# A change to a kernel

A Trainium2 kernel in raw Bass. Each change is traced through the code before it is run; then its result is given, and at the end why.

## The inputs

From the reference program:

~~~python
D_MODEL = 2048
BATCH = 1
SEQ = 256
DEPTH = 1
DEC_BATCH = 8
DEC_SEQ = 8
PAST_LEN = 2048
PAGE_SIZE = 128
D_MIX = 2 * D_MODEL
D_SSM = D_MIX // 2
D_CONV = D_MIX - D_SSM
SSD_HEAD_DIM = 64
SSD_HEADS = D_SSM // SSD_HEAD_DIM
SSD_GROUPS = 4
SSD_REP = SSD_HEADS // SSD_GROUPS
SSD_STATE = 128
SSD_CONV_W = 4
SSD_CHUNK = 128
D_XBC = D_SSM + 2 * SSD_GROUPS * SSD_STATE
CONF_CONV_W = 31
D_FF = 4 * D_MODEL
Z_END = D_SSM
XBC_END = Z_END + D_XBC
DT_END = XBC_END + SSD_HEADS
N_IN = DT_END + 2 * D_CONV
EPS = 1e-6
kernel_name = "hymba_ssd_conformer_sandwich_decoder_step"
_drawn_inputs = setup_inputs
def setup_inputs(seed: int = 0) -> dict:
    key = jax.random.key(seed)
    ks = jax.random.split(key, 24)
    nrm = lambda k, s, sc: jax.random.normal(k, s, jnp.float32) * sc
    dt0 = jnp.exp(jax.random.uniform(ks[8], (DEPTH, SSD_HEADS), jnp.float32) * (math.log(0.1) - math.log(0.001)) + math.log(0.001))
    dt_bias = dt0 + jnp.log(-jnp.expm1(-dt0))
    a_log = jnp.log(jax.random.uniform(ks[9], (DEPTH, SSD_HEADS), jnp.float32, 1.0, 16.0))
    return {
        "x_prompt": nrm(ks[0], (BATCH, SEQ, D_MODEL), 1.0),
        "x_sample": nrm(ks[1], (DEC_BATCH, DEC_SEQ, D_MODEL), 1.0),
        "state_ssm": nrm(ks[2], (DEPTH, DEC_BATCH, SSD_HEADS, SSD_HEAD_DIM, SSD_STATE), 0.3),
        "state_ssd_conv": nrm(ks[3], (DEPTH, DEC_BATCH, SSD_CONV_W - 1, D_XBC), 1.0),
        "state_conformer_conv": nrm(ks[4], (DEPTH, DEC_BATCH, CONF_CONV_W - 1, D_CONV), 0.5),
        "w_in": nrm(ks[5], (DEPTH, D_MODEL, N_IN), D_MODEL ** -0.5),
        "ssd_conv_w": nrm(ks[6], (DEPTH, SSD_CONV_W, D_XBC), SSD_CONV_W ** -0.5),
        "ssd_conv_b": nrm(ks[7], (DEPTH, D_XBC), 0.02),
        "dt_bias": dt_bias,
        "a_log": a_log,
        "d_skip": 1.0 + nrm(ks[10], (DEPTH, SSD_HEADS), 0.1),
        "ssd_norm_w": 1.0 + nrm(ks[11], (DEPTH, D_SSM), 0.05),
        "conf_conv_w": nrm(ks[12], (DEPTH, CONF_CONV_W, D_CONV), CONF_CONV_W ** -0.5),
        "conf_conv_b": nrm(ks[13], (DEPTH, D_CONV), 0.02),
        "conf_norm_w": 1.0 + nrm(ks[14], (DEPTH, D_CONV), 0.05),
        "conf_norm_b": nrm(ks[15], (DEPTH, D_CONV), 0.02),
        "w_out": nrm(ks[16], (DEPTH, D_MIX, D_MODEL), D_MIX ** -0.5),
        "norm_pre_mix": 1.0 + nrm(ks[17], (DEPTH, D_MODEL), 0.05),
        "norm_post_mix": 1.0 + nrm(ks[18], (DEPTH, D_MODEL), 0.05),
        "norm_pre_mlp": 1.0 + nrm(ks[19], (DEPTH, D_MODEL), 0.05),
        "norm_post_mlp": 1.0 + nrm(ks[20], (DEPTH, D_MODEL), 0.05),
        "w_up": nrm(ks[21], (DEPTH, D_MODEL, D_FF), D_MODEL ** -0.5),
        "w_down": nrm(ks[22], (DEPTH, D_FF, D_MODEL), D_FF ** -0.5),
    }
def setup_inputs(seed=0):
    import zlib
    import numpy as np
    out = dict(_drawn_inputs(seed))
    spreads = {}
    factors = {'conf_conv_b': 3.335, 'conf_norm_b': 6.93}
    for name, (base, spread) in spreads.items():
        noise = np.random.default_rng([zlib.crc32(name.encode()), seed]).standard_normal(out[name].shape)
        drawn = base * np.exp(spread * noise) if base else spread * noise
        out[name] = __import__('jax').numpy.asarray(drawn.astype(out[name].dtype))
    for name, factor in factors.items():
        out[name] = (out[name] * factor).astype(out[name].dtype)
    return out
~~~

## The kernel

This version passes the check below. Parts that the changes do not touch are left out, as marked.

~~~python
from contextlib import ExitStack
import numpy as np
import concourse.bass as bass
from concourse import mybir
F32 = mybir.dt.float32
F32R = mybir.dt.float32r
BF16 = mybir.dt.bfloat16
ALU = mybir.AluOpType
ACT = mybir.ActivationFunctionType
ds = bass.ds
P = 128
D = 2048
NT = D // P
SEQ = 256
NB, DS = 8, 8
TOK = SEQ + NB * DS
HEADS, HD, GROUPS, STATE = 32, 64, 4, 128
D_XBC = D + 2 * GROUPS * STATE
NX = D_XBC // P
TAPS, XTAPS = 31, 4
HALO, XHALO = TAPS - 1, XTAPS - 1
# ... lines 22 to 27 left out
VLEN = PEXT + NB * SEXT
# ... lines 29 to 33 left out
R_CONV, R_CB, R_NW, R_NB, R_SSD, R_PREMIX, R_POSTMIX, R_PREMLP, R_POSTMLP, R_XW, R_XB, R_DSKIP = (
    1, 32, 33, 34, 35, 36, 37, 38, 39, 40, 44, 0)
NROW = 45
Q_DT, Q_GLU, Q_XBC, Q_Z, Q_WC, Q_WS, Q_MLP = 0, 1, 17, 29, 37, 45, 53
# ... lines 38 to 42 left out
class Steps:
    def __init__(self, sem):
        self.sem, self.at, self.made = sem, 0, 0
    def inc(self, ins):
        ins.then_inc(self.sem, 1)
        self.at = self.at + 1
        self.made += 1
        return self.at
    def enter(self, i, first, per):
        self.top, self.per, self.first = self.at, per, first
        self.at = (i - first) * per + self.top
        self.made = 0
    def leave(self, turns):
        assert self.made == self.per, (self.made, self.per)
        self.at = self.top + turns * self.per
def build(nc, x_prompt, x_sample, state_ssm, state_ssd_conv, state_conf, w_in, ssd_conv_w, ssd_conv_b,
# ... lines 59 to 61 left out
    with ExitStack() as ctx:
        def sem(name):
            return ctx.enter_context(nc.semaphore(name))
        slab = ctx.enter_context(nc.sbuf_tensor("slab", [P, 53200], F32, align_bytes=64))
        base = (int(nc.sbuf_base) - 53200 * 4)
        cursor = [0]
        def place(name, shape, dt=F32, at=None):
            size = int(np.prod(shape[1:])) * (2 if dt == BF16 else 4)
            size = -(-size // 32) * 8
            off = cursor[0] if at is None else at
            if at is None:
                cursor[0] += size
            assert off + size <= 53200, (name, off, size)
            return nc.alloc_sbuf_tensor_at(name, shape, dt, offset=base + 4 * off)
# ... lines 76 to 78 left out
        raw = place("raw", [P, 4, 4, 256])
        whi = place("whi", [P, 4, 4, 256], F32R)
        wlo = place("wlo", [P, 4, 4, 256], F32R)
        ar = cursor[0]
        cursor[0] += 22240
        vx = place("vx", [P, NT, VLEN], at=ar)
        xb = place("xb", [P, NX, TOK], at=ar + NT * VLEN)
# ... lines 86 to 89 left out
        sst = place("sst", [NB * XHALO, D_XBC], at=ar + 15360)
# ... lines 91 to 109 left out
        par = place("par", [P, NT, NROW])
        sw = place("sw", [P, NX, XTAPS + 1])
        ident = place("ident", [P, P])
# ... lines 113 to 125 left out
        sm = cursor[0]
        xs = place("xs", [P, NX, NB * XHALO])
        xe = place("xe", [P, 2, 2, XLEN])
        vst = place("vst", [P, 2, VNEW])
# ... lines 130 to 142 stand in the diff
        hb = place("hb", [HEADS, 3, TOK], BF16, at=ar + 18432 + 9 * TOK)
        wgt = place("wgt", [P, 2, TOK], at=sm)
        h0 = place("h0", [P, 2, NB, P], at=sm + 640)
        hout = place("hout", [P, NB, P], at=sm + 2688)
        ecb = place("ecb", [P, 192], at=sm + 3712)
# ... lines 148 to 151 left out
        sq2 = place("sq2", [P, 2, TOK], at=sm)
        acc2 = place("acc2", [P, 2, TOK], at=sm + 640)
        rh = place("rh", [P, 2, TOK], at=sm + 1280)
        hs = place("hs", [P, 2, TOK], at=sm + 1920)
        t4 = place("t4", [P, 4, TOK], at=sm + 2560)
# ... lines 157 to 166 stand in the diff
        par_in, cst_in, sst_in, dcol_in = sem("par_in"), sem("cst_in"), sem("sst_in"), sem("dcol_in")
        consts = sem("consts")
        x_trans, x_copied, t1_done = sem("x_trans"), sem("x_copied"), sem("t1_done")
        par_trans, par_done = sem("par_trans"), sem("par_done")
        rms_root, diag_done, rb_mm, rb_done = sem("rms_root"), sem("diag_done"), sem("rb_mm"), sem("rb_done")
        cst_trans, cst_done, sst_trans, sst_done = (
            sem("cst_trans"), sem("cst_done"), sem("sst_trans"), sem("sst_done"))
        xt_stored, halo_zero = sem("xt_stored"), sem("halo_zero")
# ... lines 175 to 181 stand in the diff
            sem("mean_mm"), sem("mean_done"), sem("cent_done"), sem("sq_ready"), sem("sq_used"),
            sem("var_root"), sem("cn_done"), sem("silu_done"))
        bt_ready, bt_trans, btok_ready, bm_ready, cb_done = (
            sem("bt_ready"), sem("bt_trans"), sem("btok_ready"), sem("bm_ready"), sem("cb_done"))
        xst_ready, xtile_trans, xd_ready, seg_done, exp_done, mixw_done = (
            sem("xst_ready"), sem("xtile_trans"), sem("xd_ready"), sem("seg_done"), sem("exp_done"),
            sem("mixw_done"))
        h0_in = [sem("h0_in0"), sem("h0_in1")]
        h0_trans, h0t_ready, pstart_done, hts_ready = (
            sem("h0_trans"), sem("h0t_ready"), sem("pstart_done"), sem("hts_ready"))
        selt_ready = sem("selt_ready")
        ecb_mm, ecb_ready, st_done, hnew_done, pst_done, y_done, y_read, g_done = (
            sem("ecb_mm"), sem("ecb_ready"), sem("st_done"), sem("hnew_done"), sem("pst_done"),
            sem("y_done"), sem("y_read"), sem("g_done"))
        hout_out, pst_out = sem("hout_out"), sem("pst_out")
        gss_done, gn_mm, gn_root, gn_done = sem("gss_done"), sem("gn_mm"), sem("gn_root"), sem("gn_done")
        xr_in, acc_done, rms_mm, root2, rb2_done, t4_done, x1_done = (
            sem("xr_in"), sem("acc_done"), sem("rms_mm"), sem("root2"), sem("rb2_done"), sem("t4_done"),
            sem("x1_done"))
        rh_done, hs_done, hhi_done, hid_ready = sem("rh_done"), sem("hs_done"), sem("hhi_done"), sem("hid_ready")
        ot_trans, ot_copied, y_out, old_rows = sem("ot_trans"), sem("ot_copied"), sem("y_out"), sem("old_rows")
# ... lines 203 to 211 left out
        def v_sample1(t, lo, hi):
            return vx[:, t, PEXT:VLEN].rearrange("p (b j) -> p b j", b=NB)[:, :, lo:hi]
        def seqs(ap):
            return ap.rearrange("p (b j) -> p b j", b=NB)
# ... lines 216 to 218 left out
        @block.sync
        def _(sp):
            for c in range(2):
# ... lines 222 to 231 stand in the diff
            def body(mat, pair0, cols, i):
                for p in range(2):
                    for kq in range(4):
                        load(mat[:, 4 * kq:4 * kq + 4, ds(cols[p] , 256)], pair0 + 2 * i + p, kq)
            with sp.Fori(0, 8) as i:
# ... lines 237 to 254 left out
        def _(pool):
            st = Steps(pool_step)
            pool.dma_start(prow[R_CONV:R_CONV + TAPS, :], conf_conv_w[0]).then_inc(par_in, 16)
# ... lines 258 to 261 left out
            pool.dma_start(prow[R_XW:R_XW + XTAPS, :], ssd_conv_w[0, :, 0:D]).then_inc(par_in, 16)
            pool.dma_start(prow[R_XB:R_XB + 1, :], ssd_conv_b[:, 0:D]).then_inc(par_in, 16)
            pool.dma_start(dsk[:], d_skip).then_inc(dsk_in, 16)
            pool.dma_start(prow2[0:XTAPS, :], ssd_conv_w[0, :, D:D_XBC]).then_inc(par_in, 16)
            pool.dma_start(prow2[XTAPS:XTAPS + 1, :], ssd_conv_b[:, D:D_XBC]).then_inc(par_in, 16)
# ... lines 267 to 303 left out
            pool.affine_select(out=blk[:], in_=blk[:], compare_op=ALU.is_ge, fill=0.0, base=64 + DS - 1,
                               pattern=[[DS, NB]], channel_multiplier=-1).then_inc(consts, 1)
# ... lines 306 to 308 left out
            pool.dma_start(sst[:], state_ssd_conv[0].rearrange("b j d -> (b j) d")).then_inc(sst_in, 16)
            pool.dma_start(dcol[:, 0:1], dt_bias.rearrange("o h -> h o")).then_inc(dcol_in, 16)
            pool.dma_start(dcol[:, 1:2], a_log.rearrange("o h -> h o")).then_inc(dcol_in, 16)
            pool.dma_start(s_cc[0, :, 0:HALO - DS, :], state_conf[0, :, DS:HALO, :]).then_inc(old_rows, 16)
# ... lines 313 to 316 left out
            pool.memset(vx[:, :, 0:HALO], 0.0).then_inc(halo_zero, 1)
            def plain():
                pool.sem_inc(pool_turn, 1)
            def gather_v(i):
                pool.wait_ge(read_dve, i + 1)
                if not (isinstance(i, int) and i == 0):
                    pool.wait_ge(vt_done, i)
                plain()
                pool.tensor_copy(vst[:, :, 0:HALO], v_prompt(2 * i, 2, SEQ, PEXT))
                for n in range(2):
                    last = pool.tensor_copy(seqs(vst[:, n, HALO:VNEW]), v_sample1(2 * i + n, HALO, SEXT))
                last.then_inc(vst_ready, 1)
            def store_v(i):
                pool.wait_ge(vtok_ready, i + 1)
                pool.dma_start(p_cc[0, 0, :, ds(256 * i, 256)], vtok[0:HALO, :]).then_inc(vout, 16)
                pool.dma_start(s_cc[0, :, HALO - DS:HALO, ds(256 * i, 256)], vtok[HALO:VNEW, :]
                               ).then_inc(vout, 16)
            def sum_tile(j):
                pool.wait_ge(conv_turn, j + 2)
                pool.wait_ge(pool_step, st.at)
                plain()
# ... lines 338 to 351 stand in the diff
                    pool.wait_ge(xwt_done, i)
                plain()
                pool.tensor_copy(xw[:, p, :, 0:XHALO], xe[:, p, :, XPEXT - XHALO:XPEXT])
                for n in range(2):
                    last = pool.tensor_copy(
                        seqs(xw[:, p, n, XHALO:XNEW]), seqs(xe[:, p, n, XPEXT:XLEN])[:, :, XSEXT - XHALO:XSEXT])
                last.then_inc(xw_ready, 1)
            def store_x(i):
                pool.wait_ge(xtok_ready, i + 1)
# ... lines 361 to 381 stand in the diff
                g = zg[:, 4 * i + j, :]
                if j == 0:
                    st.inc(pool.tensor_tensor(gss[:, i, :], g, g, ALU.mult))
                    return
                v = st.inc(pool.tensor_tensor(sqp[:], g, g, ALU.mult))
# ... lines 387 to 400 left out
            pool.sem_inc(gss_done, 1)
# ... lines 402 to 415 left out
            with pool.Fori(0, 8) as r:
                st.enter(r, 0, 2)
                pool.wait_ge(read_dve, 8 + r + 1)
                square_pair(2 * r)
                st.leave(8)
            pool.sem_inc(acc_done, 1)
# ... lines 422 to 428 left out
            pool.sem_inc(acc_done, 1)
# ... lines 430 to 433 left out
            for r in range(8):
                pool.wait_ge(read_dve, 32 + r + 1)
# ... lines 436 to 440 left out
            pool.sem_inc(acc_done, 1)
# ... lines 442 to 445 left out
        def _(act):
            st = Steps(act_step)
            def split(pair, kq, width=256):
                act.wait_ge(raw_ready[kq], 16 * (pair + 1))
                if not (isinstance(pair, int) and pair == 0):
                    act.wait_ge(weights_used, 4 * pair + kq - 3)
                act.activation(whi[:, kq, :, 0:width], raw[:, kq, :, 0:width], ACT.Copy).then_inc(hi_done, 1)
            def ahead(pair0, i, c):
                split(pair0 + 2 * i + (c + 2) // 4, (c + 2) % 4)
# ... lines 455 to 471 left out
            act.activation(sw[:, 0:NT, :], par[:, :, R_XW:R_XB + 1], ACT.Copy).then_inc(par_done, 1)
            act.wait_ge(rb_mm, 1)
            act.activation(rb[:], ps[:, 4, 0:TOK], ACT.Copy).then_inc(rb_done, 1)
# ... lines 475 to 477 left out
            for t in range(NT):
                act.wait_ge(x_trans, t + 1)
                act.activation(xt0[:, t, :], ps[:, t % 4, 0:TOK], ACT.Copy).then_inc(x_copied, 1)
# ... lines 481 to 485 left out
            split(Q_DT, 2, P)
            split(Q_DT, 3, P)
            split(Q_GLU, 0)
# ... lines 489 to 503 stand in the diff
                    act.wait_ge(dcol_in, 32)
                    act.activation(hw[:, 0, :], ps[0:HEADS, 4, 0:TOK], ACT.Identity, bias=dcol[:, 0:1]
# ... lines 506 to 518 left out
            def sigmoid(i):
                act.wait_ge(weights_used, 4 * (Q_GLU + 2 * i) + 4)
                if not (isinstance(i, int) and i == 0):
                    act.wait_ge(read_dve, i)
                act.activation(sg[:], gemm_bank(0), ACT.Sigmoid).then_inc(read_act, 1)
            def v_rows(i):
                act.wait_ge(vt_done, i + 1)
# ... lines 526 to 540 stand in the diff
                        v_rows(i - 1)
            glu(0)
            with act.Fori(1, 8) as i:
                glu(i)
            def xbc_evac(i, p):
                r = 2 * i + p
                act.wait_ge(weights_used, 4 * (Q_XBC + r) + 4)
                if not (isinstance(i, int) and i == 0):
                    act.wait_ge(xconv_done, r - 1)
                    act.wait_ge(xw_ready, r - 1)
                buf = xe[:, p, :, XPEXT:XLEN].rearrange("p n (b j) -> p n b j", b=NB)
# ... lines 552 to 562 stand in the diff
                act.wait_ge(xwt_done, i + 1)
                if not (isinstance(i, int) and i == 0):
                    act.wait_ge(xout, 32 * i)
                act.activation(xtok[:], ps[0:XNEW, 5, :], ACT.Copy).then_inc(xtok_ready, 1)
            def xbc(i):
# ... lines 568 to 573 stand in the diff
                        xbc_evac(i, 0)
                    if c == 5:
                        xbc_silu(i, 0)
                        if first:
                            v_rows(7)
                        else:
# ... lines 580 to 586 stand in the diff
            def z_silu(i, p):
                act.wait_ge(weights_used, 4 * (Q_Z + 2 * i + p) + 4)
                act.activation(zg[:, ds(4 * i + 2 * p, 2), :], gemm_bank(p), ACT.Silu).then_inc(read_act, 1)
# ... lines 590 to 595 stand in the diff
                        x_rows(5)
                    if c == 3:
                        z_silu(i, 0)
                    if c == 7:
                        z_silu(i, 1)
# ... lines 601 to 611 left out
            for c in range(8):
                ahead(Q_Z, 3, c)
                if c == 1:
                    act.wait_ge(mean_mm, 1)
                    act.activation(rb[:], ps[:, 4, 0:TOK], ACT.Copy, scale=1.0 / D).then_inc(mean_done, 1)
# ... lines 617 to 623 left out
            act.activation(rb[:], ps[:, 4, 0:TOK], ACT.Sqrt, bias=eps[:, 0:1], scale=1.0 / D).then_inc(var_root, 1)
# ... lines 625 to 630 left out
            def conf_hi(t):
                act.wait_ge(silu_done, t + 1)
                if t == 0:
                    act.wait_ge(weights_used, 4 * Q_WC)
                act.activation(ahi[:, t, 0:SEQ], vx[:, t, 0:SEQ], ACT.Copy)
                act.activation(seqs(ahi[:, t, SEQ:TOK]), v_sample1(t, 0, DS), ACT.Copy).then_inc(ahi_done, 1)
# ... lines 637 to 641 left out
            def stage_x(T):
                if not (isinstance(T, int) and T == 0):
                    act.wait_ge(xtile_trans, T)
                act.activation(xst[:], xb[:, T, :], ACT.Copy).then_inc(xst_ready, 1)
            def stage_b(i):
                if not (isinstance(i, int) and i == 0):
                    act.wait_ge(cb_done, i)
                act.activation(bt[:], xb[:, NT + i, :], ACT.Copy).then_inc(bt_ready, 1)
# ... lines 650 to 659 left out
            def wc(i, final=False):
                for j in range(4):
                    T = 4 * i + j
                    first = isinstance(i, int) and i == 0 and j == 0
# ... lines 664 to 724 left out
            act.activation(rb[:], ps[:, 4, 0:TOK], ACT.Sqrt, bias=eps[:, 0:1], scale=1.0 / D).then_inc(root2, 1)
# ... lines 726 to 731 left out
            def up(q, i, start=False):
                for c in range(8):
# ... lines 734 to 738 left out
                    if c % 4 == 3:
# ... lines 740 to 744 left out
                        act.activation(hhi[:, ds(4 * i + 2 * p, 2), :], hs[:], ACT.Copy).then_inc(hhi_done, 1)
            def down(q, i, last=False):
                for c in range(8):
                    if not (last and c >= 6):
                        ahead(q_down(q), i, c)
                    if c % 4 == 3 and isinstance(q, int) and q == 0:
                        p = c // 4
                        act.wait_ge(weights_used, 4 * (q_down(q) + 2 * i + p) + 4)
# ... lines 753 to 770 left out
            act.activation(rb[:], ps[:, 4, 0:TOK], ACT.Sqrt, bias=eps[:, 0:1], scale=1.0 / D).then_inc(root2, 1)
# ... lines 772 to 787 left out
        @block.vector
        def _(dve):
            st = Steps(dve_step)
# ... lines 791 to 798 stand in the diff
            dve.wait_ge(consts, 3)
            v = st.inc(dve.reciprocal(ss[:, 0:3], ss[:, 0:3]))
            dve.wait_ge(dve_step, v)
            for c in range(3):
                last = dve.tensor_scalar(diag[:, c, :], ident[:], ss[:, c:c + 1], None, ALU.mult)
# ... lines 804 to 814 left out
            for t in range(NT):
# ... lines 816 to 818 left out
                dve.tensor_tensor(t1[:, t % 2, :], ps[:, t % 4, 0:TOK], rb[:], ALU.mult).then_inc(t1_done, 1)
# ... lines 820 to 826 left out
            def chain(ins):
                dve.wait_ge(dve_step, st.inc(ins))
# ... lines 829 to 831 left out
            def dt_part(c):
# ... lines 833 to 853 left out
                if c == 3:
# ... lines 855 to 866 left out
                    dve.tensor_tensor(seqs(hw[:, DL, SEQ:TOK]),
                                      seqs(hw[:, E, SEQ:TOK])[:, :, DS - 1:DS].to_broadcast([HEADS, NB, DS]),
                                      seqs(hw[:, E, SEQ:TOK]), ALU.subtract).then_inc(dt_dve, 1)
# ... lines 870 to 876 left out
                if c in (5, 6):
                    r, dst = ((E, cum3), (ECUM, ecum3))[c - 5]
# ... lines 879 to 888 left out
            def make_v(i):
                dve.wait_ge(weights_used, 4 * (Q_GLU + 2 * i + 1) + 4)
                dve.wait_ge(read_act, i + 1)
                dve.tensor_tensor(v_prompt(2 * i, 2, HALO, PEXT), ps[:, 2:4, 0:SEQ], sg[:, :, 0:SEQ], ALU.mult)
                for n in range(2):
                    last = dve.tensor_tensor(v_sample1(2 * i + n, HALO, SEXT), seqs(ps[:, 2 + n, SEQ:TOK]),
# ... lines 895 to 926 stand in the diff
                            dve.wait_ge(halo_zero, 1)
                            dve.wait_ge(cst_done, NT)
                    else:
                        conv(i - 1, c)
                    if c == 7:
                        make_v(i)
            glu(0)
            with dve.Fori(1, 8) as i:
                st.enter(i, 1, CONV_STEPS)
                glu(i)
                st.leave(7)
# ... lines 938 to 965 stand in the diff
                    if c == 7:
                        xconv(i, 1)
            xbc(0)
            with dve.Fori(1, 6) as i:
                st.enter(i, 1, CONV_STEPS + 2 * XCONV_STEPS)
                xbc(i)
# ... lines 972 to 978 stand in the diff
                st.enter(i, 1, CONV_STEPS)
                z(i)
                st.leave(2)
            def on_group(gg, op, sem_, chained):
                m = rb[:, 0:SEQ].unsqueeze(1).to_broadcast([P, 4, SEQ])
                dve.tensor_tensor(v_prompt(4 * gg, 4, 0, SEQ), v_prompt(4 * gg, 4, 0, SEQ), m, op)
                for n in range(4):
                    v = v_sample1(4 * gg + n, 0, DS)
# ... lines 987 to 993 stand in the diff
                    dve.wait_ge(msum_done, 1)
                    for gg in range(4):
                        on_group(gg, ALU.subtract, cent_done, False)
            dve.wait_ge(var_root, 1)
            v = st.inc(dve.reciprocal(rb[:], rb[:]))
            dve.wait_ge(dve_step, v)
# ... lines 1000 to 1002 left out
            for t in range(NT):
                dve.wait_ge(ahi_done, NT + t + 1)
                dve.tensor_tensor(alo[:, t, 0:SEQ], vx[:, t, 0:SEQ], ahi[:, t, 0:SEQ].bitcast(F32), ALU.subtract)
                dve.tensor_tensor(seqs(alo[:, t, SEQ:TOK]), v_sample1(t, 0, DS),
                                  seqs(ahi[:, t, SEQ:TOK].bitcast(F32)), ALU.subtract).then_inc(act_ready, 1)
            xt3 = ps[:, 4, 0:384].rearrange("p (c h d) -> p c h d", c=3, h=2)
            def wc(i):
                for j in range(4):
                    T = 4 * i + j
                    first = isinstance(i, int) and i == 0 and j == 0
# ... lines 1013 to 1048 left out
                    dve.wait_ge(dve_step, v)
                    dve.tensor_tensor(pst[:], ps[:, 4, P:2 * P], s0s[:], ALU.add).then_inc(pst_done, 1)
# ... lines 1051 to 1055 left out
                    dve.wait_ge(dve_step, v2)
                    dve.tensor_tensor(ysum[:, P:TOK], ysum[:, P:TOK], yoff[:], ALU.add).then_inc(y_read, 1)
# ... lines 1058 to 1095 left out
            for g in range(4):
# ... lines 1097 to 1101 left out
                for n in range(4):
                    t = 4 * g + n
                    dve.scalar_tensor_tensor(out=mix[:, t, :], in0=t4[:, n, :],
                                             scalar=par[:, t, R_POSTMIX:R_POSTMIX + 1], in1=xr[:, t, :],
                                             op0=ALU.mult, op1=ALU.add).then_inc(x1_done, 1)
# ... lines 1107 to 1115 left out
            def up(q, i, start=False):
                for c in range(8):
# ... lines 1118 to 1122 left out
                    if c % 4 == 3:
                        p = c // 4
                        n = 8 * q + 2 * i + p
                        dve.wait_ge(weights_used, 4 * (q_up(q) + 2 * i + p) + 4)
# ... lines 1127 to 1132 left out
            def down(q, i, last=False):
                for c in range(8):
                    if not (last and c >= 6):
                        ahead(q_down(q), i, c)
                    if c % 4 == 3 and not (isinstance(q, int) and q == 0):
                        p = c // 4
                        dve.wait_ge(weights_used, 4 * (q_down(q) + 2 * i + p) + 4)
                        m = ya[:, ds(4 * i + 2 * p, 2), :]
                        dve.tensor_tensor(m, gemm_bank(p), m, ALU.add).then_inc(read_dve, 1)
# ... lines 1142 to 1147 left out
            with dve.Fori(1, 3) as q:
# ... lines 1149 to 1152 left out
                dve.wait_ge(read_dve, 8 * q + 16)
# ... lines 1154 to 1160 left out
            dve.wait_ge(dve_step, v)
            dve.wait_ge(read_dve, 40)
            for g in range(4):
# ... lines 1164 to 1167 left out
                for n in range(4):
                    t = 4 * g + n
                    dve.scalar_tensor_tensor(out=mix[:, t, :], in0=t4[:, n, :],
                                             scalar=par[:, t, R_POSTMLP:R_POSTMLP + 1], in1=mix[:, t, :],
                                             op0=ALU.mult, op1=ALU.add).then_inc(x1_done, 1)
# ... lines 1173 to 1179 stand in the diff
                        kk = 4 * kq + k
                        wh, wl = whi[:, kq, k, n * P:(n + 1) * P], wlo[:, kq, k, n * P:(n + 1) * P]
                        pe.matmul(out, wh, hi[:, kk, :], start=(kk == 0), stop=False)
                        pe.matmul(out, wh, lo[:, kk, :], start=False, stop=False)
                        last = pe.matmul(out, wl, hi[:, kk, :], start=False, stop=(kk == NT - 1))
                last.then_inc(weights_used, 1)
# ... lines 1186 to 1208 left out
            pe.matmul(ps[:, 4, P:SEQ], ones[:], diag[:, 1, :], start=True, stop=True)
            pe.matmul(ps[:, 4, SEQ:TOK], ones[:], diag[:, 2, 0:64], start=True, stop=True).then_inc(rb_mm, 1)
            for t in range(4, NT):
                turn_x(t)
# ... lines 1213 to 1231 stand in the diff
                pe.wait_ge(act_ready, 4 * kq + 4)
                granule(Q_DT, kq, 4, ahi, alo, tiles=1)
            def turn_dt():
                pe.wait_ge(dt_dve, 3)
                for c, off in enumerate((0, P, TOK - P)):
                    last = pe.transpose(ps[:, 4, c * 96:(c + 1) * 96], hst[:, off:off + P], ident[0:96, 0:96])
                last.then_inc(dt_trans, 1)
# ... lines 1239 to 1245 stand in the diff
                    last = pe.transpose(ps[0:VNEW, 5, n * P:(n + 1) * P], vst[:, n, :], ident[:])
                last.then_inc(vt_done, 1)
            def glu(i):
                first = isinstance(i, int) and i == 0
                for p in range(2):
                    if first:
                        pe.wait_ge(x_copied, NT)
                    elif p == 0:
                        pe.wait_ge(read_act, i)
                    else:
                        pe.wait_ge(read_dve, i)
# ... lines 1257 to 1266 stand in the diff
                            turn_v(i - 1)
            glu(0)
            with pe.Fori(1, 8) as i:
                glu(i)
# ... lines 1271 to 1281 left out
            def xbc(i):
                first = isinstance(i, int) and i == 0
                for p in range(2):
                    if first:
                        pe.wait_ge(*((read_act, 8) if p == 0 else (read_dve, 8)))
                    else:
                        pe.wait_ge(read_act, 8 + 2 * i + p - 1)
                    for kq in range(4):
                        granule(Q_XBC + 2 * i + p, kq, 2 * p, ahi, alo)
                        if p == 1 and kq == 0:
                            turn_v(7) if first else turn_xw(i - 1)
# ... lines 1293 to 1295 left out
            def z(i, tail=False):
                for p in range(2):
                    pe.wait_ge(read_act, 20 + 2 * i + p - 1)
                    for kq in range(4):
                        granule(Q_Z + 2 * i + p, kq, 2 * p, ahi, alo)
                        if isinstance(i, int) and i == 0 and p == 1 and kq == 0:
                            turn_xw(5)
                        if tail and p == 0 and kq == 0:
                            pe.wait_ge(msum_done, 1)
                            pe.wait_ge(dt_ready, 1)
                            pe.matmul(ps[:, 4, 0:TOK], ones[:], msum[:], start=True, stop=True
                                      ).then_inc(mean_mm, 1)
                        if tail and p == 1:
                            pe.wait_ge(sq_ready, kq + 1)
                            if kq == 0:
                                pe.wait_ge(mean_done, 1)
                            for n in range(4):
                                last = pe.matmul(ps[:, 4, 0:TOK], ones[:], sqb[:, n, :],
                                                 start=(kq == 0 and n == 0), stop=(kq == 3 and n == 3))
                            last.then_inc(sq_used, 1)
# ... lines 1316 to 1319 left out
            def scan_front(i, j):
                T = 4 * i + j
                first = isinstance(i, int) and i == 0 and j == 0
# ... lines 1323 to 1375 left out
            def scan_back(i, j):
                T = 4 * i + j
                first = isinstance(i, int) and i == 0 and j == 0
# ... lines 1379 to 1402 left out
            def wc(i):
                first = isinstance(i, int) and i == 0
# ... lines 1405 to 1508 left out
~~~

## The check

Each version is built for the chip and then run in the instruction-level simulator with its race detector on. The run must end, and the outputs must be finite and agree with the reference within bounds. A version can fail by a data race, a semaphore race, a deadlock, NaN or inf, wrong values, a read of memory that it has not written, or a refusal by the build. The simulator fills memory that was never written with NaN and refuses most reads of bytes that still belong to an earlier tile.

## Change 1, to the kernel above

~~~diff
--- before.py
+++ after.py
@@ -130,13 +130,14 @@
         vtok = place("vtok", [VNEW, 256])
         xw = place("xw", [P, 2, 2, XNEW])
         xtok = place("xtok", [XNEW, 512])
-        vacc = place("vacc", [P, TOK])
+        vacc = place("vacc", [P, 2, TOK])
         sg = place("sg", [P, 2, TOK])
         msum = place("msum", [P, TOK])
+        own = cursor[0]
         sqb = place("sqb", [P, 4, TOK])
-        t1 = place("t1", [P, 2, TOK], at=sm + 4320)
-        ss = place("ss", [P, 4], at=sm + 4960)
-        diag = place("diag", [P, 3, P], at=sm + 4968)
+        t1 = place("t1", [P, 2, TOK], at=own)
+        ss = place("ss", [P, 4], at=own + 640)
+        diag = place("diag", [P, 3, P], at=own + 648)
         dsk = place("dsk", [1, HEADS], at=sm)
         hw = place("hw", [HEADS, 8, TOK], at=ar + 18432)
         hst = place("hst", [96, TOK], at=ar + 18432 + 8 * TOK)
@@ -157,10 +158,11 @@
         rb2 = place("rb2", [P, TOK], at=sm + 3840)
         ps = ctx.enter_context(nc.psum_tensor("ps", [P, 8, 512], F32))
         raw_ready = [sem(f"raw_ready{s}") for s in range(4)]
-        hi_done, lo_done, weights_used = sem("hi_done"), sem("lo_done"), sem("weights_used")
+        hi_done, weights_used = sem("hi_done"), sem("weights_used")
+        lo_done = [sem(f"lo_done{s}") for s in range(4)]
         ahi_done, act_ready = sem("ahi_done"), sem("act_ready")
         read_act, read_dve = sem("read_act"), sem("read_dve")
-        pool_turn = sem("pool_turn")
+        pool_turn, act_turn = sem("pool_turn"), sem("act_turn")
         act_step, dve_step, pool_step = sem("act_step"), sem("dve_step"), sem("pool_step")
         x_in = [sem(f"x_in{c}") for c in range(3)]
         dsk_in = sem("dsk_in")
@@ -175,7 +177,7 @@
         dt_act, dt_dve, dt_trans, dt_ready = sem("dt_act"), sem("dt_dve"), sem("dt_trans"), sem("dt_ready")
         vst_ready, vt_done, vtok_ready, vout = (
             sem("vst_ready"), sem("vt_done"), sem("vtok_ready"), sem("vout"))
-        conv_turn, msum_done = sem("conv_turn"), sem("msum_done")
+        conv_turn, conv_begun, msum_done = sem("conv_turn"), sem("conv_begun"), sem("msum_done")
         xconv_done, xb_done, xw_ready, xwt_done, xtok_ready, xout = (
             sem("xconv_done"), sem("xb_done"), sem("xw_ready"), sem("xwt_done"), sem("xtok_ready"), sem("xout"))
         mean_mm, mean_done, cent_done, sq_ready, sq_used, var_root, cn_done, silu_done = (
@@ -222,10 +224,8 @@
                 sp.dma_start(xn[:, c, :], x_prompt[0, c * P:(c + 1) * P, :]).then_inc(x_in[c], 16)
             sp.dma_start(xn[0:NB * DS, 2, :], x_sample.rearrange("b s d -> (b s) d")).then_inc(x_in[2], 16)
             def load(src, pair, kq, width=256):
-                if isinstance(pair, int) and pair == 0:
-                    pass
-                else:
-                    sp.wait_ge(lo_done, 4 * pair + kq - 3)
+                if not (isinstance(pair, int) and pair == 0):
+                    sp.wait_ge(lo_done[kq], pair)
                 sp.dma_start(raw[:, kq, :, 0:width], src).then_inc(raw_ready[kq], 16)
             for kq in range(4):
                 load(in_k[:, 4 * kq:4 * kq + 4, COL_DT:COL_DT + P], Q_DT, kq, P)
@@ -338,14 +338,27 @@
                 pool.tensor_tensor(msum[:, 0:SEQ], msum[:, 0:SEQ], vx[:, j, 0:SEQ], ALU.add)
                 st.inc(pool.tensor_tensor(seqs(msum[:, SEQ:TOK]), seqs(msum[:, SEQ:TOK]),
                                           v_sample1(j, 0, DS), ALU.add))
-            gather_v(0)
+            def split(pair0, i, c):
+                pair, kq = pair0 + 2 * i + (c + 2) // 4, (c + 2) % 4
+                pool.wait_ge(hi_done, 4 * pair + kq + 1)
+                pool.tensor_tensor(wlo[:, kq, :, :], raw[:, kq, :, :], whi[:, kq, :, :].bitcast(F32),
+                                   ALU.subtract).then_inc(lo_done[kq], 1)
+            def glu(i):
+                first = isinstance(i, int) and i == 0
+                split(Q_GLU, i, 1)
+                split(Q_GLU, i, 3)
+                split(Q_GLU, i, 5)
+                if not first:
+                    store_v(i - 1)
+                split(Q_GLU, i, 7)
+                gather_v(i)
+                if not first:
+                    sum_tile(i - 1)
+            glu(0)
             with pool.Fori(1, 8) as i:
                 st.enter(i, 1, 1)
-                store_v(i - 1)
-                sum_tile(i - 1)
-                gather_v(i)
+                glu(i)
                 st.leave(7)
-            store_v(7)
             def gather_x(i, p):
                 pool.wait_ge(read_act, 8 + 2 * i + p + 1)
                 if p == 0 and not (isinstance(i, int) and i == 0):
@@ -361,21 +374,39 @@
                 pool.dma_start(p_sc[0, 0, :, ds(512 * i, 512)], xtok[0:XHALO, :]).then_inc(xout, 16)
                 pool.dma_start(s_sc[0].rearrange("b j d -> (b j) d")[:, ds(512 * i, 512)], xtok[XHALO:XNEW, :]
                                ).then_inc(xout, 16)
-            gather_x(0, 0)
-            gather_x(0, 1)
-            sum_tile(7)
+            def xbc(i):
+                split(Q_XBC, i, 1)
+                split(Q_XBC, i, 3)
+                gather_x(i, 0)
+                split(Q_XBC, i, 5)
+                if isinstance(i, int) and i == 0:
+                    store_v(7)
+                else:
+                    store_x(i - 1)
+                split(Q_XBC, i, 7)
+                gather_x(i, 1)
+                sum_tile(7 + i)
+            xbc(0)
             with pool.Fori(1, 6) as i:
                 st.enter(i, 1, 1)
-                gather_x(i, 0)
-                store_x(i - 1)
-                gather_x(i, 1)
-                sum_tile(7 + i)
+                xbc(i)
                 st.leave(5)
-            store_x(5)
-            for j in range(13, 16):
-                sum_tile(j)
+            def z(i):
+                for c in (1, 3, 5):
+                    split(Q_Z, i, c)
+                if isinstance(i, int) and i == 0:
+                    store_x(5)
+                split(Q_Z, i, 7)
+                sum_tile(13 + i)
+            z(0)
+            with pool.Fori(1, 3) as i:
+                st.enter(i, 1, 1)
+                z(i)
+                st.leave(2)
             pool.wait_ge(pool_step, st.at)
             pool.sem_inc(msum_done, 1)
+            for c in (1, 3, 5, 7):
+                split(Q_Z, 3, c)
             def square_tile(i, j):
                 pool.wait_ge(g_done, 4 * i + j + 1)
                 plain()
@@ -489,15 +520,14 @@
             split(Q_GLU, 1)
             def conv_states(batch):
                 act.wait_ge(xt_stored, 16)
-                for t in range(4 * batch, 4 * batch + 4):
+                for t in range(2 * batch, 2 * batch + 2):
                     act.wait_ge(cst_trans, t + 1)
                     act.activation(v_sample1(t, 0, HALO), ps[:, 6 + t % 2, 0:NB * HALO].rearrange(
                         "p (b j) -> p b j", b=NB), ACT.Copy).then_inc(cst_done, 1)
-            def xconv_states():
-                act.wait_ge(sst_trans, 1)
-                act.activation(xs[:, 0:12, :], ps[:, 7, 0:288].rearrange("p (t r) -> p t r", t=12), ACT.Copy)
-                act.activation(xs[:, 12:24, :], ps[:, 5, 0:288].rearrange("p (t r) -> p t r", t=12), ACT.Copy
-                               ).then_inc(sst_done, 1)
+            def xconv_states(h):
+                act.wait_ge(sst_trans, h + 1)
+                act.activation(xs[:, 12 * h:12 * h + 12, :], ps[:, 5, 0:288].rearrange("p (t r) -> p t r", t=12),
+                               ACT.Copy).then_inc(sst_done, 1)
             def dt_part(c):
                 if c == 0:
                     act.wait_ge(weights_used, 4)
@@ -526,15 +556,26 @@
                 if not (isinstance(i, int) and i == 0):
                     act.wait_ge(vout, 32 * i)
                 act.activation(vtok[:], ps[0:VNEW, 5, 0:256], ACT.Copy).then_inc(vtok_ready, 1)
+            def conv_begin(j):
+                act.wait_ge(conv_turn, j + 1)
+                for e, k in ((0, TAPS - 1), (1, TAPS - 2)):
+                    w = par[:, j, R_CONV + k:R_CONV + k + 1]
+                    func, b = (ACT.Copy, 0.0) if e else (ACT.Identity, par[:, j, R_CB:R_CB + 1])
+                    act.activation(vacc[:, e, 0:SEQ], vx[:, j, k:k + SEQ], func, scale=w, bias=b)
+                    last = act.activation(seqs(vacc[:, e, SEQ:TOK]), v_sample1(j, k, k + DS), func, scale=w,
+                                          bias=b)
+                last.then_inc(conv_begun, 1)
             def glu(i):
                 for c in range(8):
                     ahead(Q_GLU, i, c)
+                    if c == 0 and not (isinstance(i, int) and i == 0):
+                        act.wait_ge(read_dve, i)
+                        conv_begin(i - 1)
                     if isinstance(i, int) and i == 0:
                         dt_part(c)
-                        if 1 <= c <= 4:
-                            conv_states(c - 1)
-                        if c == 5:
-                            xconv_states()
+                        conv_states(c)
+                        if c in (2, 4):
+                            xconv_states(c // 2 - 1)
                     if c == 3:
                         sigmoid(i)
                     if c == 5 and not (isinstance(i, int) and i == 0):
@@ -552,11 +593,16 @@
                 act.activation(buf[:, :, :, 0:XHALO],
                                xs[:, ds(4 * i + 2 * p, 2), :].rearrange("p n (b j) -> p n b j", b=NB), ACT.Copy)
                 act.activation(xe[:, p, :, XHALO:XPEXT], ps[:, 2 * p:2 * p + 2, 0:SEQ], ACT.Copy)
+                for n in range(2):
+                    t = 4 * i + 2 * p + n
+                    act.activation(xb[:, t, :], ps[:, 2 * p + n, 0:TOK], ACT.Identity,
+                                   scale=sw[:, t, XTAPS - 1:XTAPS], bias=sw[:, t, XTAPS:XTAPS + 1])
                 act.activation(buf[:, :, :, XHALO:XSEXT],
                                ps[:, 2 * p:2 * p + 2, SEQ:TOK].rearrange("p n (b j) -> p n b j", b=NB),
                                ACT.Copy).then_inc(read_act, 1)
             def xbc_silu(i, p):
                 act.wait_ge(xconv_done, 2 * i + p + 1)
+                act.sem_inc(act_turn, 1)
                 t = xb[:, ds(4 * i + 2 * p, 2), :]
                 act.activation(t, t, ACT.Silu).then_inc(xb_done, 1)
             def x_rows(i):
@@ -568,6 +614,8 @@
                 first = isinstance(i, int) and i == 0
                 for c in range(8):
                     ahead(Q_XBC, i, c)
+                    if c == 0:
+                        conv_begin(7 + i)
                     if c == 1 and not first:
                         xbc_silu(i - 1, 1)
                     if c == 3:
@@ -580,7 +628,7 @@
                             x_rows(i - 1)
                     if c == 7:
                         xbc_evac(i, 1)
-            act.wait_ge(sst_done, 1)
+            act.wait_ge(sst_done, 2)
             xbc(0)
             with act.Fori(1, 6) as i:
                 xbc(i)
@@ -590,6 +638,8 @@
             def z(i):
                 for c in range(8):
                     ahead(Q_Z, i, c)
+                    if c == 0:
+                        conv_begin(13 + i)
                     if isinstance(i, int) and i == 0 and c == 1:
                         xbc_silu(5, 1)
                     if isinstance(i, int) and i == 0 and c == 5:
@@ -791,8 +841,10 @@
             def split(pair, kq, width=256):
                 dve.wait_ge(hi_done, 4 * pair + kq + 1)
                 dve.tensor_tensor(wlo[:, kq, :, 0:width], raw[:, kq, :, 0:width],
-                                  whi[:, kq, :, 0:width].bitcast(F32), ALU.subtract).then_inc(lo_done, 1)
-            def ahead(pair0, i, c):
+                                  whi[:, kq, :, 0:width].bitcast(F32), ALU.subtract).then_inc(lo_done[kq], 1)
+            def ahead(pair0, i, c, shared=False):
+                if shared and c % 2:
+                    return
                 split(pair0 + 2 * i + (c + 2) // 4, (c + 2) % 4)
             dve.memset(vacc[:], 0.0).then_inc(conv_turn, 1)
             dve.wait_ge(rms_root, 1)
@@ -895,32 +947,33 @@
                                              seqs(sg[:, n, SEQ:TOK]), ALU.mult)
                 last.then_inc(read_dve, 1)
                 dve.wait_ge(read_dve, i + 1)
-            CUTS = [31, 27, 23, 19, 15, 11, 7, 3, 0]
-            tap_at = [0, 0]
+            CUTS = [29, 29, 25, 21, 17, 13, 9, 4, 0]
+            part_at = [0] * 4
             def conv(j, c):
-                acc = (vacc[:, 0:SEQ], seqs(vacc[:, SEQ:TOK]))
                 if c == 0:
-                    dve.wait_ge(conv_turn, j + 1)
+                    return
+                if c == 1:
+                    dve.wait_ge(conv_begun, j + 1)
                 for k in range(CUTS[c] - 1, CUTS[c + 1] - 1, -1):
-                    w = par[:, j, R_CONV + k:R_CONV + k + 1]
+                    e = k % 2
+                    acc = (vacc[:, e, 0:SEQ], seqs(vacc[:, e, SEQ:TOK]))
                     src = (vx[:, j, k:k + SEQ], v_sample1(j, k, k + DS))
-                    out = acc if k else src
                     for s in range(2):
-                        if k == TAPS - 1:
-                            ins = dve.tensor_scalar(acc[s], src[s], w, par[:, j, R_CB:R_CB + 1],
-                                                    ALU.mult, ALU.add)
-                        else:
-                            dve.wait_ge(dve_step, tap_at[s])
-                            ins = dve.scalar_tensor_tensor(out=out[s], in0=src[s], scalar=w, in1=acc[s],
-                                                           op0=ALU.mult, op1=ALU.add)
-                        if k == 0 and s == 1:
-                            ins.then_inc(conv_turn, 1)
-                        else:
-                            tap_at[s] = st.inc(ins)
-            CONV_STEPS = 2 * TAPS - 1
+                        if k < TAPS - 4:
+                            dve.wait_ge(dve_step, part_at[2 * e + s])
+                        part_at[2 * e + s] = st.inc(dve.scalar_tensor_tensor(
+                            out=acc[s], in0=src[s], scalar=par[:, j, R_CONV + k:R_CONV + k + 1], in1=acc[s],
+                            op0=ALU.mult, op1=ALU.add))
+                if c == 7:
+                    dve.wait_ge(dve_step, part_at[0])
+                    st.inc(dve.tensor_tensor(vx[:, j, 0:SEQ], vacc[:, 0, 0:SEQ], vacc[:, 1, 0:SEQ], ALU.add))
+                    dve.wait_ge(dve_step, part_at[1])
+                    dve.tensor_tensor(v_sample1(j, 0, DS), seqs(vacc[:, 0, SEQ:TOK]), seqs(vacc[:, 1, SEQ:TOK]),
+                                      ALU.add).then_inc(conv_turn, 1)
+            CONV_STEPS = 2 * (TAPS - 2) + 1
             def glu(i):
                 for c in range(8):
-                    ahead(Q_GLU, i, c)
+                    ahead(Q_GLU, i, c, shared=True)
                     if isinstance(i, int) and i == 0:
                         dt_part(c)
                         if c == 7:
@@ -938,28 +991,25 @@
             def xconv(i, p):
                 dve.wait_ge(read_act, 8 + 2 * i + p + 1)
                 last_at = [0] * 4
-                for k in range(XTAPS - 1, -1, -1):
+                for k in range(XTAPS - 2, -1, -1):
                     for n in range(2):
                         t = 4 * i + 2 * p + n
                         src = (xe[:, p, n, k:k + SEQ], seqs(xe[:, p, n, XPEXT:XLEN])[:, :, k:k + DS])
                         dst = (xb[:, t, 0:SEQ], seqs(xb[:, t, SEQ:TOK]))
                         w = sw[:, t, k:k + 1]
                         for s in range(2):
-                            if k == XTAPS - 1:
-                                ins = dve.tensor_scalar(dst[s], src[s], w, sw[:, t, XTAPS:XTAPS + 1],
-                                                        ALU.mult, ALU.add)
-                            else:
+                            if k < XTAPS - 2:
                                 dve.wait_ge(dve_step, last_at[2 * n + s])
-                                ins = dve.scalar_tensor_tensor(out=dst[s], in0=src[s], scalar=w, in1=dst[s],
-                                                               op0=ALU.mult, op1=ALU.add)
+                            ins = dve.scalar_tensor_tensor(out=dst[s], in0=src[s], scalar=w, in1=dst[s],
+                                                           op0=ALU.mult, op1=ALU.add)
                             if k == 0 and n == 1 and s == 1:
                                 ins.then_inc(xconv_done, 1)
                             else:
                                 last_at[2 * n + s] = st.inc(ins)
-            XCONV_STEPS = 4 * XTAPS - 1
+            XCONV_STEPS = 4 * (XTAPS - 1) - 1
             def xbc(i):
                 for c in range(8):
-                    ahead(Q_XBC, i, c)
+                    ahead(Q_XBC, i, c, shared=True)
                     conv(7 + i, c)
                     if c == 3:
                         xconv(i, 0)
@@ -972,7 +1022,7 @@
                 st.leave(5)
             def z(i):
                 for c in range(8):
-                    ahead(Q_Z, i, c)
+                    ahead(Q_Z, i, c, shared=True)
                     conv(13 + i, c)
             z(0)
             with dve.Fori(1, 3) as i:
@@ -987,7 +1037,7 @@
                     last = dve.tensor_tensor(v, v, seqs(rb[:, SEQ:TOK]), op)
                 last.then_inc(sem_, 1)
             for c in range(8):
-                ahead(Q_Z, 3, c)
+                ahead(Q_Z, 3, c, shared=True)
                 if c == 1:
                     dve.wait_ge(mean_done, 1)
                     dve.wait_ge(conv_turn, NT + 1)
@@ -1173,7 +1223,7 @@
         @block.tensor
         def _(pe):
             def granule(pair, kq, bank, hi, lo, tiles=2):
-                pe.wait_ge(lo_done, 4 * pair + kq + 1)
+                pe.wait_ge(lo_done[kq], pair + 1)
                 for n in range(tiles):
                     out = ps[:, bank + n, 0:TOK]
                     for k in range(4):
@@ -1213,19 +1263,20 @@
             def turn_conv_states(batch):
                 pe.wait_ge(par_done, 1)
                 pe.wait_ge(cst_in, 32)
-                for t in range(4 * batch, 4 * batch + 4):
+                for t in range(2 * batch, 2 * batch + 2):
                     if t >= 2:
                         pe.wait_ge(cst_done, t - 1)
                     for h in range(2):
                         last = pe.transpose(ps[:, 6 + t % 2, h * 120:h * 120 + 120], cst[:, h, t * P:(t + 1) * P],
                                             ident[0:120, 0:120])
                     last.then_inc(cst_trans, 1)
-            def turn_xconv_states():
+            def turn_xconv_states(h):
                 pe.wait_ge(sst_in, 16)
-                pe.wait_ge(cst_done, NT)
-                for t in range(NX):
-                    last = pe.transpose(ps[:, 7 if t < 12 else 5, (t % 12) * 24:(t % 12) * 24 + 24],
-                                        sst[:, t * P:(t + 1) * P], ident[0:24, 0:24])
+                if h:
+                    pe.wait_ge(sst_done, h)
+                for t in range(12):
+                    last = pe.transpose(ps[:, 5, t * 24:t * 24 + 24], sst[:, (12 * h + t) * P:(12 * h + t + 1) * P],
+                                        ident[0:24, 0:24])
                 last.then_inc(sst_trans, 1)
             pe.wait_ge(rb_done, 1)
             for kq in range(4):
@@ -1239,7 +1290,7 @@
             def turn_v(i):
                 pe.wait_ge(vst_ready, i + 1)
                 if isinstance(i, int) and i == 0:
-                    pe.wait_ge(sst_done, 1)
+                    pe.wait_ge(sst_done, 2)
                 else:
                     pe.wait_ge(vtok_ready, i)
                 for n in range(2):
@@ -1257,10 +1308,10 @@
                     for kq in range(4):
                         granule(Q_GLU + 2 * i + p, kq, 2 * p, ahi, alo)
                         c = 4 * p + kq
-                        if first and 1 <= c <= 4:
-                            turn_conv_states(c - 1)
-                        if first and c == 5:
-                            turn_xconv_states()
+                        if first:
+                            turn_conv_states(c)
+                        if first and c in (2, 4):
+                            turn_xconv_states(c // 2 - 1)
                         if first and c == 6:
                             turn_dt()
                         if not first and p == 1 and kq == 0:
~~~

### Trace

1. Hunks in order.
 - Placement: `vacc` becomes [P,2,TOK]; `t1`, `ss`, `diag` move to `own`.
 - Semaphores: `lo_done` becomes a list of four; `act_turn` and `conv_begun` are new.
 - SP `load`: waits on `lo_done[kq]`.
 - Pool: odd-`c` splits of `wlo`, and a new order of `gather_v`, `store_v`, `gather_x`, `store_x`, `sum_tile`.
 - ACT: `conv_states(c)` with two tiles each (banks 6, 7), `xconv_states(h)` (bank 5), `conv_begin` for taps 30 and 29, a pre-scaled write of `xb`, a `sem_inc` in `xbc_silu`.
 - DVE: even-`c` splits, 29 taps in two chains, `xconv` with three taps, new step constants.
 - PE: per-`kq` waits, two state tiles per granule, two bank-5 state turns.

2. Placement. From `sm`: xs 576, xe 4*347=1388 padded to 1392, vst 192, vtok 256, xw 112, xtok 512, so `vacc` starts at 3040. Before: 3040+320+640+320 = 4320, the old `sqb` start and the old `t1` offset. Now `own` = 3040+640+640+320 = 4640. The alias of `t1`/`ss`/`diag` on `sqb` is kept: 648+384 = 1032 of 1280 words. The memset of the larger `vacc` (3040..3680) does not touch `diag`. Growth is 320 words; lines placing other tiles are left out, so the total against 53200 cannot be formed. Later aliases (`hout` to 3712, `ecb` at 3712) belong to the scan phase, after conv, mean and variance.

3. `lo_done` counts. `ahead` takes kq = (c+2)%4: even c gives 2, 0 and odd c gives 3, 1. Could DVE and Pool increments of one semaphore meet the same wait? DVE gives `lo_done[3]` its value 1 (Q_DT). Pool's first split (glu 0, c=1, pair 1, kq 3) waits `hi_done` >= 8; ACT there waits `raw_ready[3]` >= 32; SP issued that load after `lo_done[3]` >= 1. Ordered. On the way back, Pool's last is `split(Q_Z, 3, 7)`: pair 29+6+2 = 37, kq 1. The next kq 3 of pair 37 belongs to DVE and passes through the load that waits `lo_done[3]` >= 37. Each semaphore reaches pair+1, which is what `granule` waits for.

4. `wlo` reuse. Pool writes `wlo` after `hi_done`; ACT's split first waited `weights_used` >= 4*pair+kq-3, the same buffer's previous granule. `raw` is reloaded after `lo_done[kq]` >= pair, which implies the hi read too. Operands are SBUF on Pool, and the op is the one DVE used; no PSUM operand.

5. State turns in glu(0). PE after granule c turns tiles 2c and 2c+1, waiting `cst_done` >= t-1; ACT copies tiles 2c, 2c+1 at its step c. c=0: t=0,1 with no wait. c=7: t=15 waits 14. ACT now waits for PE granule c; granule c needs splits of step c-2 only. Granule 3 needs Pool's c=1, which follows Pool's preamble, whose last printed item is the halo memset. Its left-out waits cannot be followed. `turn_dt` at c=6 comes after `turn_conv_states(6)`, so ACT can reach `dt_part(7)` before needing `turn_conv_states(7)`. No cycle in printed lines.

6. Bank 5. `turn_xconv_states(0)` at c=2 lost `cst_done` >= NT. That protected bank 7, which is no longer written here. Could an earlier ACT read of bank 5 be open? By c=2 PE has waited `cst_done` >= 4, so ACT is past its preamble. h=1 waits `sst_done` >= 1; `turn_v(0)` and ACT's `xbc` wait 2. Columns 12*h..12*h+12 of `xs` match the transposed tiles.

7. `conv_begin(j)`. Tap 30 with bias goes to e=0, tap 29 to e=1. DVE runs 28..0 with e=k%2; the cuts 29,25,21,17,13,9,4,0 cover every tap once. Reads of `vx` tile j: ACT waits `read_dve` >= i with j=i-1, so `make_v(0)` is done, and DVE had waited `halo_zero` and `cst_done` NT before it; ACT's own earlier halo writes are ordered through that chain as well. In xbc and z, tiles 7..15 were made in glu 3..7, before `conv_turn` reached 8. Reuse of `vacc`: `conv_turn` >= j+1 means conv(j-1)'s last add is done.

8. DVE chains. Taps 28 and 27 need only `conv_begun` >= j+1. From 26 down `k < TAPS - 4` waits the chain's own last step. At c=7 the wait on `part_at[0]` (tap 0, part 0) also covers tap 1, which has a lower step; `part_at[1]` covers the sample parts. The adds then overwrite `vx` after all tap reads. Steps: 2*29+1 = 59 = `CONV_STEPS`. `xconv`: 3*4-1 = 11 = `XCONV_STEPS`, and an xbc turn makes 59+22.

9. `xb` pre-write. Tap 3 reads `xe[3:3+SEQ]`, a copy of the same PSUM data; ACT computes scale*in+bias, as the Trainium skill states for ScalarE: Activation LUTs, with per-partition pointer operands. The final activation of `xbc_evac` carries `read_act`, and DVE waits 8+2i+p+1. `xb` tiles from 18 on lie over `sst` (ar+15360), but ACT passed `sst_done` >= 2. `sw` was written by ACT in its preamble; `weights_used` after `par_done` lies between, as far as the number of `par_done` increments (lines left out) allows. `Copy` with a pointer scale and 0.0 bias: the same page does not restrict it.

10. Deadlock in a middle glu, i=3. Pool: splits 1, 3, 5, then `store_v(2)` needs `vtok_ready` 3, made at ACT c=5 after `ahead`, after PE's `turn_v(2)` at its c=4, after `gather_v(2)` (the previous Pool turn). Split 7, `gather_v(3)` needs `read_dve` 4; `make_v(3)` needs granules up to c=7, split at c=5. Done. `sum_tile(2)` needs `conv_turn` 4, from conv(2) in the same DVE turn.

11. Deadlock in xbc. `gather_x(i,0)` sits between splits 3 and 5 and waits `xwt_done` >= i, from `turn_xw(i-1)` at PE c=4. That granule needs the c=2 split (DVE) and `xw_ready` from the previous turn. Closed. `xconv(i,0)` at DVE c=3 needs ACT's evacuation at c=3, which needs granules up to 3, split by c=1. `store_x(i-1)` follows split 5 and needs `x_rows(i-1)` at ACT c=5. At xbc(0), `store_v(7)` stands there and meets `v_rows(7)`.

12. z. Turns 0..2 do conv 13, 14, 15 on ACT, DVE and Pool alike; `conv_turn` ends at 17, which `sum_tile(15)` and DVE wait for. `msum_done` is raised before Pool's four splits for turn 3; PE waits for it after granule 0, whose split came in z(2). One Pool step per turn matches `st.enter(i, 1, 1)`.

13. Weighing. No fault was reached. What remains open is the total slab size, the legality of `Copy` with a pointer scale, and left-out preamble waits. The riskiest new access is ACT's read of `vx` in `conv_begin`, closed by `act.wait_ge(read_dve, i)`. The forecast is a pass.

Verdict before the run: it passes the check (chance of passing: 82 in 100).

### Result

The version passed the check.

## Why change 1 passed

A near version failed with a data race:

~~~text
RaceCondition: Single-core race (core 0)
WRITE(vx_54) without proper synchronization with prior op READ(vx_54) which is Activation instruction #83, but this WRITE is only synchronized with Activation instructions through #81.
Prior Instruction I-1481 : ACT Activation out=[dt.float32@vacc_101_set:[[640, 128], [1, 256]]] in=[dt.float32@vx_54_set:R[Activation_tmp_1465][[9440, 128], [1, 256]], dt.float32@par_79_set:R[Activation_tmp_1473][[720, 128], [1, 1]], dt.float32@par_79_set:R[Activation_tmp_1479][[720, 128], [1, 1]], 0] func=ActivationFunctionType.Identity 
[cut]
~~~

From that version to this one:

~~~diff
--- before.py
+++ after.py
@@ -570,4 +570,5 @@
                     ahead(Q_GLU, i, c)
                     if c == 0 and not (isinstance(i, int) and i == 0):
+                        act.wait_ge(read_dve, i)
                         conv_begin(i - 1)
                     if isinstance(i, int) and i == 0:
~~~

The easiest place to break is the new ACT read of `vx` in `conv_begin(0)`, reached at c=0 of glu(1). Its own wait, `act.wait_ge(conv_turn, j + 1)`, is met at value 1 by `dve.memset(vacc[:], 0.0).then_inc(conv_turn, 1)`, which says nothing about `vx`. The split just before it needs only `weights_used` >= 4*3+2-3 = 11, while `make_v(0)`, which writes tiles 0 and 1 on DVE, waits for 4*(1+1)+4 = 12. `act.wait_ge(read_dve, i)` with i=1 waits for the last write of `make_v(0)`.

The near version lacks exactly that line. Its message names an ACT `Identity` read of `vx` into `vacc`, 256 columns wide, which is the e=0 prompt part of `conv_begin`. The unordered write is not printed; likely it is `make_v(0)`. That writer waits for `read_act` >= 1 from `sigmoid(0)` at c=3 of glu(0) and, later on ACT, for `cst_done` >= NT from `conv_states(7)` at c=7. Both come before this read, which fits a write ordered only with ACT instructions through #81 while the read is #83.

For later turns `conv_turn` would do: at i=2, value 2 comes after conv(0), which follows `make_v(0)`, the writer of tile 1. The rule comes from code and message: a reader on another engine needs an increment that follows the producing write.

The trace in hindsight. The forecast was right. Step 7 decided it, and step 13 named the same read and the same line as the riskiest.
Step 7 is false in "tiles 7..15 were made in glu 3..7, before `conv_turn` reached 8": value 8 comes from conv(6) at c=7 of glu(7), just before `make_v(7)` writes tiles 14 and 15. The conclusion holds, because tile 14 is read only at `conv_turn` >= 15 and tile 15 at 16.
Step 3 took the Q_DT split of kq 3 from a left-out line; steps 5, 9 and 11 leaned on left-out preamble and `turn_xw` lines. The result settles the doubts of step 13 for the check: slab size, `Copy` with a pointer scale, preamble waits. A chip run: not run.

To carry over. When part of a chain moves to another engine, check its first trip: a turn semaphore already satisfied by a setup memset does not order the new reader after the producer of its input, so it needs a wait that shows that producer's write complete, such as one on that producer's own increment.
